# A change to a kernel

A Trainium2 kernel in Tile. Each change is traced through the code before it is run; then its result is given, and at the end why.

## The inputs

From the reference program:

~~~python
D_MODEL = 1024
BATCH = 1
SEQ = 512
DEPTH = 1
CHUNK = 64
Q_BLOCK = 128
PLE_DIM = 256
D_FF = 4 * D_MODEL
EPS = 1e-6
GLA_HEADS = 4
GLA_DK = D_MODEL // 16
GLA_DV = D_MODEL // 8
GLA_GATE_RANK = 16
GLA_TAU = 16.0
GLA_WIDTH = GLA_HEADS * GLA_DV
MLA_HEADS = 8
MLA_NOPE = 64
MLA_ROPE = 32
MLA_V = 64
MLA_QK = MLA_NOPE + MLA_ROPE
MLA_Q_RANK = 256
MLA_KV_RANK = 128
MLA_WIDTH = MLA_HEADS * MLA_V
ROPE_THETA = 10000.0
D_MIX = GLA_WIDTH + MLA_WIDTH
IN_SPLITS = (GLA_HEADS * GLA_DK, GLA_HEADS * GLA_DK, GLA_WIDTH, GLA_GATE_RANK,
             GLA_WIDTH, MLA_Q_RANK, MLA_KV_RANK, MLA_ROPE)
D_IN = (GLA_HEADS * GLA_DK * 2 + GLA_WIDTH * 2 + GLA_GATE_RANK
        + MLA_Q_RANK + MLA_KV_RANK + MLA_ROPE)
DEPTH_2 = 2
N_MIXERS = 2
POOL_WINDOWS = (2, 4, 8, 16)
POOL_GROUPS = len(POOL_WINDOWS)
POOL_GW = D_MODEL // POOL_GROUPS
N_HEADS = 16
HEAD_DIM = D_MODEL // N_HEADS
LEFT_CHUNKS = 8
BAND_CHUNKS = LEFT_CHUNKS + 1
BAND = BAND_CHUNKS * CHUNK
REL_CLIP = 256
def setup_inputs(seed=0):
    out = dict(first_inputs(seed))
    for name, value in second_inputs(seed + 1).items():
        if name != "x":
            out[name + "_2"] = value
    return out
def setup_inputs(seed=0):
    import zlib
    import numpy as np
    out = dict(_drawn_inputs(seed))
    spreads = {}
    factors = {'gla_gate_b': 2.862,
     'mla_q_norm': 5.756,
     'mla_kv_norm': 3.155,
     'qk_norm_q': 5.426,
     'qk_norm_k': 5.377,
     'ple_norm': 4.417,
     'b_ple_gate': 4.48,
     'mix_norm_2': 5.76,
     'ffn_norm_2': 4.712,
     'pool_b_2': 4.63,
     'attn_q_norm_2': 8.0,
     'attn_k_norm_2': 8.0,
     'attn_rel_bias_2': 8.0,
     'ffn_conv_b_2': 6.759}
    for name, (base, spread) in spreads.items():
        noise = np.random.default_rng([zlib.crc32(name.encode()), seed]).standard_normal(out[name].shape)
        drawn = base * np.exp(spread * noise) if base else spread * noise
        out[name] = __import__('jax').numpy.asarray(drawn.astype(out[name].dtype))
    for name, factor in factors.items():
        out[name] = (out[name] * factor).astype(out[name].dtype)
    return out
~~~

## The kernel

This version passes the check below. Parts that the changes do not touch are left out, as marked.

~~~python
from contextlib import ExitStack
import numpy as np
import concourse.bass as bass
import concourse.tile as tile
from concourse import mybir
from concourse._compat import with_exitstack
F32 = mybir.dt.float32
F32R = mybir.dt.float32r
I32 = mybir.dt.int32
AF = mybir.ActivationFunctionType
OP = mybir.AluOpType
AX = mybir.AxisListType
P = 128
T = 512
NT = T // P
# ... lines 16 to 21 left out
LEVELS = (64, 32, 16, 8, 4, 2, 1)
# ... lines 23 to 25 left out
RC1 = 6.28125
RC2 = 0.00193500518798828125
RC3 = TWO_PI - RC1 - RC2
MAGIC = 12582912.0
def groups(n, most):
    k = -(-n // most)
    size = [n // k + (i < n % k) for i in range(k)]
    at, out = 0, []
    for s in size:
        out.append(list(range(at, at + s)))
        at += s
    return out
QG1 = [1] * (FF1 // P // 4)
QG2 = [1] + [2] * (FF2 // P // 4 - 1) + [1] * 2
PHASES = (("b11", 0, True, "a11"), ("b21", 1, True, "a12"), ("n3", 2, True, "sum"), ("n2", 0, False, "sum"),
          ("n1", 0, False, "low"), ("b22", 0, False, "sum"), ("t4", 3, True, "a22"))
ORDER = (2, 0, 1, 3, 6, 4, 5)
LOADS = (("sum", 0, -3, (2,)), ("a11", 0, 1, ()), ("a12", 1, 2, ()), ("low", 2, 2.5, (3,)), ("a22", 3, 4, ()))
ADDED = {2: 3, 3: 1}
GIVEN = {0: "a11", 1: "a12", 4: "low", 5: "sum", 6: "a22"}
COLS = {}
ncol = 0
for _name, _n in (
    ("attn_norm", 8), ("mlp_norm", 8), ("ple_norm", 8), ("b_ple", 8), ("mix0", 8), ("mix1", 8), ("ffn0", 8),
    ("ffn1", 8), ("pool_b", 8), ("pool_s", 8), ("q_norm", 2), ("kv_norm", 1), ("mla_gq", 1), ("mla_gk", 1),
    ("att_gq", 1), ("att_gk", 1), ("cw0", 66), ("cw1", 66), ("cb0", 22), ("cb1", 22),
):
    COLS[_name] = ncol
    ncol += _n
class Pace:
    def __init__(self):
        self.free = dict.fromkeys(("tensor", "vector", "scalar", "gpsimd", "sync"), 0.0)
        self.ready, self.open, self.banks, self.table = {}, {}, [0.0] * 8, None
        self.mine, self.again, self.step = set(), set(), 0
    def allot(self, tile):
        self.ready[tile.tensor.name] = self.banks.pop(0)
        self.open[tile.tensor.name] = (0, 0.0)
    def give_up(self, n):
        for name in sorted(self.open, key=lambda k: self.open[k][0])[-n:]:
            self.banks.append(self.open.pop(name)[1])
    @staticmethod
    def size(x):
        return int(np.prod(x.shape[1:]))
    def note(self, engine, op, args, kw):
        aps = [x for x in list(args) + list(kw.values()) if hasattr(x, "tensor") and hasattr(x, "free_size")]
        outs = aps[:1] + ([kw["accum_out"]] if kw.get("accum_out") is not None else [])
        ins = aps[1:] + (aps[:1] if op == "copy_predicated" else [])
        n, m = self.size(outs[0]), max([self.size(x) for x in ins], default=0)
        if engine == "tensor":
            if op == "transpose":
                cost = 0.109
# ... lines 77 to 83 stand in the diff
            if any(n > 1 and x.free_size() == 1 for x in ins):
                cost += 0.063
        elif engine == "scalar":
            cost = 0.09 + n / 1190 + (0.093 if len(outs) > 1 or hasattr(kw.get("scale"), "tensor") else 0)
        elif op == "dma_start":
            cost = 1.0 if engine == "gpsimd" else outs[0].shape[0] * n * 4 / 360e3
        elif engine == "gpsimd":
            cost = 0.23 + 0.165 * n if kw.get("op") == OP.pow else 0.1 + n / (350 if ins else 1400)
        if engine == "scalar":
            f = next((str(x) for x in args if isinstance(x, mybir.ActivationFunctionType)), "")
            if any(f.endswith(x) for x in ("Exp", "Ln", "Sin", "Silu", "Sigmoid")) and f != self.table:
                self.table = f
                cost += 1.28
        needs = ins + [x for x in outs if x.tensor.name not in self.mine or engine != "tensor"]
        start = max([self.free[engine]] + [self.ready.get(x.tensor.name, 0.0) for x in needs])
        if engine == "tensor":
            self.mine.add(outs[0].tensor.name)
            if outs[0].tensor.name in self.again:
                start = max(start, self.open.get(outs[0].tensor.name, (0, 0.0))[1])
        self.free[engine] = start + cost
        self.step += 1
        if engine != "tensor":
            for x in ins:
                if x.tensor.name in self.open:
                    self.open[x.tensor.name] = (self.step, start + cost + 0.08)
        for x in outs:
            self.ready[x.tensor.name] = start + cost + (2.0 if engine == "sync" else 7.0 if op == "dma_start" else 0.08)
class Engine:
    def __init__(self, pace, name, real):
        self.pace, self.name, self.real = pace, name, real
    def __getattr__(self, op):
        call = getattr(self.real, op)
        def issue(*args, **kw):
            self.pace.note(self.name, op, args, kw)
            return call(*args, **kw)
        return issue
class Engines:
    def __init__(self, pace, nc):
        for name in pace.free:
            setattr(self, name, Engine(pace, name, getattr(nc, name)))
class Norm:
    def __init__(self, gain):
        self.gain, self.xs, self.acc, self.count = gain, [None] * KD, None, 0
        self.only, self.keep = gain in ("mlp_norm", "ffn0", "ffn1"), gain in ("ffn0", "ffn1")
        self.ms = self.r = self.R = None
        self.low, self.blocks = [None] * 4, {p[0]: [None] * 4 for p in PHASES}
        self.plain = False
    def has(self, k):
        return lambda: self.xs[k] is not None
    def has_r(self):
        return self.r is not None
    def has_row(self):
        return self.R is not None
class Quad:
    def __init__(self, src):
        self.src, self.tile, self.first, self.own, self.plain = src, {}, False, False, False
class Block:
    NS, N3, NSM = 59, 8, 48
    NW, NL = 4, 7
    AHEAD_M, AHEAD_A = (1, 1), (4, 2)
    SLACK = -0.1
# ... lines 145 to 151 stand in the diff
        self.pace = Pace()
        self.tc, self.nc, self.a = tc, Engines(self.pace, tc.nc), a
        self.sp = ctx.enter_context(tc.tile_pool(name="sp", bufs=1))
        self.pp = ctx.enter_context(tc.tile_pool(name="pp", bufs=1, space=bass.MemoryType.PSUM))
        ctx.enter_context(tc.manual_schedule())
        self.tasks, self.issued = [], 0
        self.units, self.loaded, self.ready_units = [], {}, {}
        self.n_load = self.n_split = self.n_use = self.n_free = 0
        self.banks = 0
        self.done, self.lazy, self.help, self.most = set(), self.LAZY[0], self.HELP[0], 3
    def spawn(self, gen, prio):
        self.issued += 1
        self.tasks.append([(prio, self.issued), gen, None])
        self.step(self.tasks[-1])
    def step(self, task):
        try:
            task[2] = next(task[1])
        except StopIteration:
            self.tasks = [u for u in self.tasks if u is not task]
    def drive(self):
        ready = self.pace.ready
        while self.tasks:
            for t in sorted(self.tasks, key=lambda t: t[0]):
                while callable(t[2]) and t[2]() and t in self.tasks:
                    self.step(t)
            able = [(max([ready.get(x.tensor.name, 0.0) for x in t[2]], default=0.0), t) for t in self.tasks
                    if not callable(t[2])]
            if not able:
                if any(callable(t[2]) and t[2]() for t in self.tasks):
                    continue
                assert not self.tasks, "tasks wait for each other"
                return
            now = self.pace.free["tensor"] + self.SLACK
            best = min([(t[0], t) for at, t in able if at <= now], default=None, key=lambda e: e[0])
            self.step(best[1] if best else min(able, key=lambda e: (e[0], e[1][0]))[1])
    def has(self, what):
        return lambda: what in self.done
    def room(self, most=None):
        most = self.ROOM if most is None else most
        return lambda: self.banks <= most
    def slot(self, name, dt=F32, shape=(P, T)):
        return self.sp.tile(list(shape), dt, tag="s2", bufs=self.NS, name=name)
    def slot3(self, name, dt=F32, shape=(P, 768)):
        return self.sp.tile(list(shape), dt, tag="s3", bufs=self.N3, name=name)
    def small(self, name, n, dt=F32):
        return self.sp.tile([P, 16], dt, tag="sm", bufs=self.NSM, name=name)[:, :n]
    def bank(self, name):
        self.banks += 1
        assert self.banks <= 8
        t = self.pp.tile([P, T], F32, tag="ps", bufs=8, name=name)
# ... lines 202 to 206 left out
    def col(self, name, i=0, rows=slice(0, P)):
        c = COLS[name] + i
        return self.cols[rows, c:c + 1]
    def plan_loads(self):
        self.loads, known = [], set()
        for n, u in enumerate(self.units):
            if not isinstance(u[0], str):
                self.loads.append((n, n, u[0], u[1], None, ()))
            elif u[1] not in known:
                known.add(u[1])
                for name, block, at, more in LOADS:
                    at = -5 if u[1].first and name == "sum" else at
                    self.loads.append((n + at, u[1], u[1].src[block], 1024, name, more))
# ... lines 220 to 238 left out
    def split_unit(self):
# ... lines 240 to 251 left out
        for cs in (slice(0, cols // 2), slice(cols // 2, cols)):
            nc.scalar.activation(h[:, cs], t[:, cs], AF.Copy)
            self.sub(l[:, cs], t[:, cs], h[:, cs].bitcast(F32))
# ... lines 255 to 273 left out
    def unit(self, *shape):
# ... lines 275 to 278 left out
        assert cols == shape[0] * shape[1], (cols, shape)
        self.got = tuple(t[:, :cols].rearrange("p (k n) -> p k n", k=shape[0]) for t in self.ready_units.pop(n))
# ... lines 281 to 284 left out
    def first(self, aps, **cost):
        p = self.pace
        n, at = p.size(aps[0]), max(p.ready.get(x.tensor.name, 0.0) for x in aps)
        done = {e: max(p.free[e], at) + c[0] + n * c[1] + c[2] for e, c in cost.items()}
# ... lines 289 to 292 left out
    def mul(self, out, a, b):
        e = self.first((out, a, b), vector=(0.07, 1 / 960, 0), gpsimd=(0.1, 1 / 430, self.help))
        getattr(self.nc, e).tensor_mul(out, a, b)
    def scaled(self, out, src, col):
        if self.first((out, src, col), vector=(0.13, 1 / 1920, 0), scalar=(0.18, 1 / 1190, self.TURN)) == "vector":
            self.nc.vector.tensor_scalar(out, src, col, None, op0=OP.mult)
        else:
            self.nc.scalar.activation(out, src, AF.Copy, scale=col)
    def copy(self, out, ps):
        if self.first((out, ps), vector=(0.07, 1 / 960, self.TURN), scalar=(0.09, 1 / 1190, 0)) == "vector":
            self.nc.vector.tensor_copy(out, ps)
        else:
            self.nc.scalar.activation(out, ps, AF.Copy)
    def mm3(self, out, a, b, start, stop):
        mm = self.nc.tensor.matmul
        mm(out, a[0], b[0], start=start, stop=False, skip_group_check=True)
        mm(out, a[0], b[1], start=False, stop=False, skip_group_check=True)
        mm(out, a[1], b[0], start=False, stop=stop, skip_group_check=True)
    def hilo(self, name, src, scale=None, rows=P, cols=T):
# ... lines 312 to 314 left out
        if scale is None:
            nc.scalar.activation(hh, src, AF.Copy)
            nc.vector.tensor_sub(ll, src, hh.bitcast(F32))
        else:
            nc.scalar.activation(hh, src, AF.Copy, scale=scale)
# ... lines 320 to 325 left out
    def fm(self, ps, unit, acts, at=0, n=None):
        n = n or unit[0].shape[1]
        for k in range(n):
            yield lambda: acts[k] is not None
            yield [*unit, *acts[k]]
            self.mm3(ps, (unit[0][:, at + k], unit[1][:, at + k]), acts[k], k == 0, k == n - 1)
# ... lines 332 to 345 left out
    def prep(self, norm, d, x, row=True):
# ... lines 347 to 349 left out
    def prep_blocks(self, norm, d, x, row=True):
        k, col = d % 4, self.col(norm.gain, d)
        L, R = slice(0, T // 2), slice(T // 2, T)
# ... lines 353 to 357 left out
    def blocks_low(self, norm, k, x, col, h, l):
        L, R = slice(0, T // 2), slice(T // 2, T)
# ... lines 360 to 371 left out
        self.nc.scalar.activation(h, n, AF.Copy, scale=col)
        self.nc.vector.scalar_tensor_tensor(l, n, col, h.bitcast(F32), op0=OP.mult, op1=OP.subtract)
        norm.blocks["n1"][k] = h, l
    def blocks_high(self, norm, k, x, col, h, l):
        nc = self.nc
        L, R = slice(0, T // 2), slice(T // 2, T)
# ... lines 378 to 383 left out
        nc.scalar.activation(n, x, AF.Copy, scale=col)
# ... lines 385 to 395 left out
        nc.scalar.activation(t[:, L], n[:, L], AF.Copy)
        nc.vector.tensor_sub(t[:, R], n[:, L], t[:, L].bitcast(F32))
        norm.blocks["t4"][k] = t[:, L], t[:, R]
    def square(self, norm, x, row=True, late=True):
# ... lines 400 to 409 left out
    def stats(self, norm, row):
# ... lines 411 to 415 left out
        ps = self.bank("pst")
        for j in range(NT):
            nc.tensor.matmul(ps[:, j:j + 1], norm.acc[:, j * P:(j + 1) * P], self.ones[:, :1], start=True, stop=True,
                             skip_group_check=True)
# ... lines 420 to 428 left out
        for j in range(NT):
            if late:
                nc.scalar.activation(dg[:, j * P:(j + 1) * P], self.ident, AF.Copy, scale=norm.r[:, j:j + 1])
# ... lines 432 to 436 left out
        ps = self.bank("psr")
        nc.tensor.matmul(ps, self.ones, dg, start=True, stop=True)
        R = self.slot("R")
        nc.scalar.activation(R, ps, AF.Copy)
        self.free()
        norm.R = R
    def add_to(self, m, ps, after):
        yield lambda: self.x[m] is not None
        yield [ps, self.x[m]]
        if after == self.store and m == KD - 1:
            for cs in (slice(0, T // 2), slice(T // 2, T)):
                self.nc.vector.tensor_add(self.x[m][:, cs], self.x[m][:, cs], ps[:, cs])
                self.nc.sync.dma_start(self.a["out"][m][:, cs], self.x[m][:, cs])
# ... lines 450 to 456 left out
    def units_mix(self):
        a = self.a
        u = [(a["w_ckv"][0], 1024), (a["w_cq"][0], 1024), (a["w_cq"][1], 1024), (a["w_misc"][0], 512)]
        for ft in range(2):
            u += [(a["w_gqk"][i], 1024) for i in (ft, 2 + ft)]
            u += [(a[w][i], 1024) for w in ("w_gv", "w_gr") for i in (2 * ft, 2 * ft + 1)]
        out = [(a["w_out"][i], 1024) for i in range(8)]
        return u + out
    def mix_start(self, norm):
# ... lines 466 to 473 left out
        ps = self.bank("warm")
# ... lines 475 to 515 left out
        def later():
# ... lines 517 to 521 left out
            nc.vector.tensor_mul(self.gkc[:96], self.col("mla_gq", rows=slice(0, 96)),
                                 self.col("mla_gk", rows=slice(0, 96)))
            yield from self.rope_tables(pi, inv)
        return later()
    def rope_tables(self, pi, inv):
# ... lines 527 to 545 left out
        for i, key in enumerate("qk"):
            t = self.slot("rope" + key)
            for m, src in enumerate((c, s)):
                dst = t[:, m * 128:(m + 1) * 128].rearrange("p (j h i) -> p j h i", j=NT, h=2)
                g = self.rows[:, 128 + 32 * i:160 + 32 * i].rearrange("p (h i) -> p h i", h=2)
                sv = src.rearrange("p (j i) -> p j i", j=NT)
                for h in range(2):
                    v.tensor_mul(dst[:, :, h, :], sv, g[:, None, h, :].to_broadcast([P, NT, 16]))
            self.rope[key] = (t[:, :128].rearrange("p (j n) -> p j n", j=NT), t[:, 128:256].rearrange("p (j n) -> p j n", j=NT))
        self.done.add("rope")
    def latent(self, i, ps, norm):
# ... lines 557 to 562 left out
        else:
            t = self.slot("misc")
            s.activation(t[:48], ps[:48], AF.Copy)
# ... lines 566 to 572 left out
    def lat_stats(self, norm):
        nc, v = self.nc, self.nc.vector
        ps = self.bank("pls")
        for g, tiles in enumerate((self.lat[:1], self.lat[1:])):
            for j in range(NT):
                for i, t in enumerate(tiles):
                    nc.tensor.matmul(ps[:, g * NT + j:g * NT + j + 1], t[2][:, j * P:(j + 1) * P], self.ones[:, :1],
                                     start=i == 0, stop=i == len(tiles) - 1, skip_group_check=True)
# ... lines 581 to 598 left out
    def rotate(self, out, src, tab, j, n):
        v = self.nc.vector
        C, S = (t[:, j] if j is not None else t for t in tab)
# ... lines 602 to 604 left out
        if j is not None:
            C = C[:, None, :].to_broadcast([P, n, 32])
            S = S[:, None, :].to_broadcast([P, n, 32])
# ... lines 608 to 611 left out
    def mla(self, norm):
# ... lines 613 to 615 left out
        yield [t[2] for t in self.lat]
# ... lines 617 to 619 left out
        ps = self.bank("pkr")
# ... lines 621 to 626 left out
        v.tensor_mul(ks, ps[:, :128].rearrange("p (j i) -> p j i", j=NT), norm.r[:, :, None].to_broadcast([P, NT, 32]))
# ... lines 628 to 634 left out
        vm, km = [None] * NT, [self.slot3("km", shape=(P, 8, 96)) for j in range(NT)]
        qm = [self.slot3("qm", shape=(P, 8, 96)) for j in range(NT)]
        qscale = [self.small("qs", 8) for j in range(NT)]
        parts = [0]
        def keys(j, pk, pv):
# ... lines 640 to 643 left out
            s.activation(vm[j], pv, AF.Copy, scale=self.f[:, j:j + 1])
# ... lines 645 to 654 left out
            v.tensor_mul(km[j][:, :, :64], pk.rearrange("p (h i) -> p h i", h=8), ck[:, :, None].to_broadcast([P, 8, 64]))
            self.free()
            v.tensor_mul(km[j][:, :, 64:], krot[:, j, None, :].to_broadcast([P, 8, 32]),
                         rk[:, :, None].to_broadcast([P, 8, 32]))
            parts[0] += 1
        def queries(g, j, ps):
            hs = slice(4 * g, 4 * g + 4)
            yield [ps]
            s.activation(qm[j][:, hs], ps[:, :384].rearrange("p (h i) -> p h i", h=4), AF.Copy)
# ... lines 664 to 693 left out
        def heads():
            for pr in range(4):
# ... lines 696 to 698 left out
                for h in (2 * pr, 2 * pr + 1):
                    for src, sc in ((qm, None), (km, self.gkc[:96])):
# ... lines 701 to 706 left out
                        if sc is None:
                            s.activation(t, ps[:96], AF.Copy)
                        else:
                            s.activation(t, ps[:96], AF.Copy, scale=sc)
# ... lines 711 to 718 left out
    def attend(self, pr, vals, scale, bias, name, ahead, scored):
# ... lines 720 to 724 left out
        def tile_of_queries(t):
            n = (t + 1) * P
            yield self.room(5)
            yield [t for e in qk for pair in e for t in pair]
            pss = [self.bank(name + "sc") for h in range(2)]
            qs = slice(t * P, (t + 1) * P)
# ... lines 731 to 737 left out
            nb, sums, rs = (self.small(name + x, 2) for x in ("nb", "su", "rs"))
# ... lines 739 to 766 left out
            v.reciprocal(rs, sums)
            for h in range(2):
                self.scaled(pts[h][:, :n], pts[h][:, :n], rs[:, h:h + 1])
# ... lines 770 to 785 left out
            for u in side:
                for k in range(u + 1):
                    for h in range(2):
                        nc.tensor.matmul(ob[h * 64:(h + 1) * 64, u * P:(u + 1) * P], vals(k, h),
                                         turned[u][h][:, k * P:(k + 1) * P], start=k == 0, stop=k == u,
                                         skip_group_check=True)
                del turned[u]
            count[1] += len(side)
        def finish():
            yield lambda: count[1] == NT
            yield [ob]
            self.att[pr] = self.hilo("om", ob)
            self.free()
        for t in (3, 2, 1, 0):
            yield lambda: count[0] - count[1] < ahead and count[0] - count[2] < scored
# ... lines 801 to 804 left out
    def gla_inputs(self, norm, ft):
        v = self.nc.vector
        def finish(i, ps):
# ... lines 808 to 815 left out
            (self.gk if i else self.gq)[ft] = t
# ... lines 817 to 821 left out
            yield from self.fm(ps, unit, norm.xs)
            self.used(ps)
            self.spawn(finish(i, ps), 0)
    def gla_values(self, norm, ft):
        v, s = self.nc.vector, self.nc.scalar
        for which in range(2):
            yield self.room(self.ROOM - 1)
            pss = [self.bank("pgv") for b in range(2)]
            yield from self.tm(norm.xs, pss)
            yield norm.has_r
            dst = [self.slot("gg" if which else "vg") for b in range(2)]
            for j in range(NT):
                cs = slice((j % 2) * 256, (j % 2 + 1) * 256)
                s.activation(dst[j // 2][:, cs], pss[j // 2][:, cs], AF.Silu if which else AF.Copy, scale=norm.r[:, j:j + 1])
            self.free(2)
            if which:
                for t in dst:
                    t4 = t.rearrange("p (h i) -> p h i", h=4)
                    self.mul(t4, t4, self.rows[:, None, :128].to_broadcast([P, 4, 128]))
                self.gg[ft] = dst
            else:
                self.vg[ft] = dst
    def gla_gate(self):
        nc, v, s = self.nc, self.nc.vector, self.nc.scalar
        yield lambda: self.gl is not None
        zs = []
        for b in range(2):
            yield self.room(6)
            yield [self.gl, self.w2]
            ps = self.bank("pz")
            for c in range(2):
                j = 2 * b + c
                nc.tensor.matmul(ps[:, c * 256:(c + 1) * 256], self.gl[32:49, j * P:(j + 1) * P], self.w2[32:49],
                                 start=True, stop=True, skip_group_check=True)
            yield [ps]
            na, z = self.slot("na"), self.slot("lz")
            s.activation(na, ps, AF.Abs)
            v.tensor_scalar(z, ps, 0.0, None, op0=OP.min)
            self.free()
            zs.append((na, z))
        self.gl = None
        for na, z in zs:
            s.activation(na, na, AF.Exp, scale=-1.0)
        for na, z in zs:
            s.activation(na, na, AF.Ln, bias=self.ones[:, :1])
        la = []
        for na, z in zs:
            yield [na, z]
            v.tensor_sub(z, z, na)
            yield [z]
            h, l = self.slot("lah", F32R), self.slot("lal", F32R)
# ... lines 873 to 886 stand in the diff
        yield [qk]
        pd = self.bank("pd")
        for j in range(NT):
            nc.tensor.matmul(pd[:, 2 * j:2 * j + 2], qk[:, j * P:(j + 1) * P], self.halves, start=True, stop=True,
                             skip_group_check=True)
        diag = self.small("diag", 8)
        v.tensor_copy(diag, pd[:, :8])
        self.free()
        del qk
        dec, sct, out = {}, {}, []
# ... lines 897 to 903 stand in the diff
                    yield self.room(7)
                    yield [h, l, self.gla_m[i]]
                    ps = self.bank("pe")
                    nc.tensor.matmul(ps[:, :n], h, self.gla_m[i][:, :n], start=True, stop=False)
                    nc.tensor.matmul(ps[:, :n], l, self.gla_m[i][:, :n], start=False, stop=True)
                    e = self.slot("dec")
                    s.activation(e[:, :n], ps[:, :n], AF.Exp)
                    self.free()
                    es.append(e)
                q, k, kk = gq[:, js], gk[:, js], []
# ... lines 914 to 930 stand in the diff
                self.mul(c[:, P:2 * P], es[2][:, P:2 * P], k)
                v.tensor_copy(c[:, 2 * P:2 * P + 1], es[2][:, P - 1:P])
                dec[j] = kk, c
        def scores():
            for j in range(NT):
                yield lambda: j in dec and len(sct) < self.SCT
                sc = self.slot("sct")
                self.mul(sc[:, :2 * P].rearrange("p (h t) -> p h t", h=2), self.ident[:, None, :].to_broadcast([P, 2, P]),
                         diag[:, 2 * j:2 * j + 2, None].to_broadcast([P, 2, P]))
# ... lines 940 to 951 stand in the diff
                        v.copy_predicated(
                            sc[:, :2 * P].rearrange("p (c n a b) -> p c n a b", c=2, a=2, b=hb)[:, :, :, 1, :],
                            mk[:, None].to_broadcast([P, 2, 64 // hb, hb]),
                            ps[:, at:at + P].rearrange("p (c n b) -> p c n b", c=2, b=hb))
                    self.free()
                sct[j] = sc
                self.scored += 1
        def finish(b, ou):
            yield lambda: self.gg[ft] is not None
            yield [ou]
            sq = self.slot("osq")
            s.activation(sq, ou, AF.Square)
            yield [sq]
            ss = self.small("oss", 4)
            v.tensor_reduce(ss, sq.rearrange("p (h i) -> p h i", h=4), axis=AX.X, op=OP.add)
            v.tensor_scalar(ss, ss, 1.0 / 128, EPS, op0=OP.mult, op1=OP.add)
            ro = self.power("ro", ss, 4)
            yield [ro]
            on = self.slot("on")
            for hd in range(4):
                hs = slice(hd * P, (hd + 1) * P)
                v.scalar_tensor_tensor(on[:, hs], ou[:, hs], ro[:, hd:hd + 1], self.gg[ft][b][:, hs], op0=OP.mult, op1=OP.mult)
            yield self.room(7)
            yield [on]
            og = self.og[2 * ft:2 * ft + 2]
            ps = self.bank("pot")
            for h in range(2):
                for c in range(2):
                    nc.tensor.transpose(ps[:, h * 256 + c * P:h * 256 + (c + 1) * P], on[:, c * 256 + h * P:c * 256 + (h + 1) * P],
                                        self.ident)
            bs = slice(b * 256, (b + 1) * 256)
            for h in range(2):
                s.activation(og[h][0][:, bs], ps[:, h * 256:(h + 1) * 256], AF.Copy)
            for h in range(2):
                v.tensor_sub(og[h][1][:, bs], ps[:, h * 256:(h + 1) * 256], og[h][0][:, bs].bitcast(F32))
            self.free()
            out.append(b)
            if len(out) == 2:
                self.done.add(f"gla{ft}")
        self.spawn(decays(), self.PG + ft)
        self.spawn(scores(), self.PG + ft)
        yield lambda: self.vg[ft] is not None
        states = [self.slot("state") for i in range(2)]
        for t in states:
            nc.gpsimd.memset(t[:, :2 * P], 0.0)
        for h in range(2):
            self.og.append((self.slot("ogh", F32R), self.slot("ogl", F32R)))
        for j in range(NT):
            state, new = states[j % 2], states[(j + 1) % 2]
            yield lambda: j in sct
            c = dec.pop(j)[1]
            vs = [self.vg[ft][j // 2][:, (j % 2) * 256 + h * P:(j % 2) * 256 + (h + 1) * P] for h in range(2)]
# ... lines 1004 to 1014 left out
            for h in range(2):
                hs = slice(h * P, (h + 1) * P)
                nc.tensor.matmul(ps[:, hs], sct[j][:, hs], vs[h], start=h == 0, stop=False, skip_group_check=True)
            if j:
                nc.tensor.matmul(ps[:, :2 * P], c[:, :P], state[:, :2 * P], start=False, stop=True, skip_group_check=True)
# ... lines 1020 to 1026 left out
            if j + 1 < NT:
# ... lines 1028 to 1030 left out
                for h in range(2):
                    nc.tensor.matmul(ps[h * 64:(h + 1) * 64, :P], kd[:, h * 64:(h + 1) * 64], vs[h], start=True, stop=True,
                                     skip_group_check=True)
                for h in range(2):
                    rs, hs = slice(h * 64, (h + 1) * 64), slice(h * P, (h + 1) * P)
                    if j:
                        v.scalar_tensor_tensor(new[rs, hs], state[rs, hs], c[rs, 2 * P:2 * P + 1], ps[rs, :P], op0=OP.mult,
                                               op1=OP.add)
                    else:
                        v.tensor_copy(new[rs, hs], ps[rs, :P])
                self.free()
    def part_out(self, acts, after=lambda m: None):
        n = len(acts)
        for u in range(n):
            yield from self.unit(8, 128)
            unit = self.got
            for i in range(8 // n):
                yield self.room()
                ps = self.bank("pw")
                yield from self.fm(ps, unit, acts, i * n, n)
                if i == 8 // n - 1:
                    self.used(ps)
                self.spawn(self.add_to(8 // n * u + i, ps, after), 0)
    def load_x(self, name):
        tiles = [self.slot(name) for d in range(KD)]
        for d in range(KD):
            self.nc.sync.dma_start(tiles[d], self.a["xT"][d])
        return tiles
    def mix(self, norm, after):
        self.att = [None] * 4
        self.lat, self.kr_raw, self.gl, self.wu = [None] * 3, None, None, None
        self.gq, self.gk, self.vg, self.gg, self.og, self.la = [None] * 2, [None] * 2, [None] * 2, [None] * 2, [], None
        later = self.mix_start(norm)
        self.spawn(self.splitter(), 0)
        self.spawn(later, 4)
        self.spawn(self.mla_weights(), 5)
        self.spawn(self.mla(norm), self.PM)
        self.spawn(self.gla_gate(), self.PG)
        for ft in range(2):
            self.spawn(self.gla(ft), self.PG + ft)
        for i in range(4):
            n = 128 if i < 3 else 64
            yield from self.unit(8, n)
            unit = self.got
            yield self.room()
            ps = self.bank("pl")
            yield from self.fm(ps if i < 3 else ps[:64], unit, norm.xs)
            self.used(ps)
            self.spawn(self.latent(i, ps, norm), 0)
        for ft in range(2):
            yield from self.gla_inputs(norm, ft)
            yield from self.gla_values(norm, ft)
        norm.xs = unit = None
        self.x = [None] * KD
        def load():
            last = self.freed_by[-1]
            for d in range(KD):
                yield [last]
                self.x[d] = last = self.slot("x")
                self.nc.sync.dma_start(last, self.a["xT"][d])
        self.spawn(load(), 1)
        yield lambda: None not in self.att[:2] and "gla0" in self.done
        yield from self.part_out(self.og[:2] + self.att[:2])
        yield self.has("gla1")
# ... lines 1095 to 1101 stand in the diff
        q, left = -1, sum(sizes)
        for g, n in enumerate(sizes):
            for i in range(n):
                left -= 1
                if q < 0:
                    order.append((q, 0))
                    units += plain
                elif q in more:
                    quads[q].plain = True
                    for at in (2, 3, 0, 1):
                        order.append((q, at))
                        units.append((quads[q].src[at], 1024))
                else:
                    most = 0 if q == 0 else -(-len(wait) // (n - i)) if left else len(wait) - 2
                    quads[q].first, quads[q].own = q == (0 in more), q == 0 or left + most == 0
                    for at, ph in enumerate(ORDER):
                        order.append((q, ph))
                        units.append(("quad", quads[q], ph))
                        for _ in range(((5, 2, 6, 3) if i and q > 1 + (0 in more) else (5, 6, 4, 3))[:min(most, len(wait))].count(at)):
                            order.append(wait[0][:2])
                            units.append(wait.pop(0)[2])
                q += 1
            for w in wait:
                order.append(w[:2])
                units.append(w[2])
            wait = [("down", (g, u), x) for u, x in enumerate(downs[g])]
        for w in wait:
            order.append(w[:2])
            units.append(w[2])
        return units, order, quads
    def first_tiles(self, norm, take, acts):
        yield self.room(3)
        ps = [self.bank("pf") for w in range(4)]
        for u in range(4):
            yield from self.unit(8, P)
            unit = self.got
            for k in range(2 * u, 2 * u + 2):
                yield lambda: norm.xs[k] is not None
                for w in range(4):
                    yield [*unit, *norm.xs[k]]
                    i = 4 * (k % 2) + w
                    self.mm3(ps[w], (unit[0][:, i], unit[1][:, i]), norm.xs[k], k == 0, k == KD - 1)
            self.used(ps[3])
        self.spawn(self.first_out(norm, ps, take, acts), -2)
    def first_out(self, norm, ps, take, acts):
        rows = [[self.slot3("qr")[:, :T] for w in range(2)] for r in range(2)]
        yield norm.has_row
        for w in range(4):
            yield [ps[w], norm.R]
            take(rows[w // 2][w % 2], ps[w], norm.R)
            self.free()
            if w % 2:
                self.spawn(self.finish(acts, rows, w // 2, 0), -1)
    def plain_row(self, norm, ps, take, acts, rows, r, at):
# ... lines 1156 to 1161 left out
        self.spawn(self.finish(acts, rows, r, at), -1)
    def quads(self, norm, order, quads, sizes, last, after, take, finish, late=None):
# ... lines 1164 to 1168 left out
        ps = quad = rows = None
        for what, i in order:
# ... lines 1171 to 1178 left out
            if quads[what].plain:
                at = what + 1 - group.index(group[what + 1])
# ... lines 1181 to 1193 left out
                if i % 2:
                    self.spawn(self.plain_row(norm, ps, take, acts[group[what + 1]], rows, i // 2, at), -2)
# ... lines 1196 to 1204 left out
            if quad is None:
                if late is not None and what == sum(sizes) - 2:
                    self.spawn(late(), 5)
                ps, quad = [None] * 5, {"norm": norm, "take": take, "rows": [None, None], "left": [2, 2],
                                        "acts": acts[group[what + 1]], "at": what + 1 - group.index(group[what + 1])}
# ... lines 1210 to 1230 left out
    def quad_step(self, i, ps, quad, own):
        s, v = self.nc.scalar, self.nc.vector
        yield [ps[4 if i == 5 and own else PHASES[i][1]]]
        if i in (0, 3, 4):
            name = {0: "c1", 3: "u2", 4: "u4"}[i]
            t = self.slot(name)
            s.activation(t, ps[0], AF.Copy)
# ... lines 1238 to 1271 left out
    def quad_row(self, quad, r, half, src):
# ... lines 1273 to 1277 left out
        cs = slice(half * T // 2, (half + 1) * T // 2)
        for w in range(2):
            quad["take"](quad["rows"][r][w][:, cs], src[:, w * (T // 2):(w + 1) * (T // 2)], norm.R[:, cs])
        quad["left"][r] -= 1
        if quad["left"][r] == 0:
            self.spawn(self.finish(quad["acts"], quad["rows"], r, quad["at"]), -1)
# ... lines 1284 to 1294 left out
    def units_mlp(self):
        a = self.a
        at, downs = 0, []
        for n in QG1:
            downs.append([(a["w_down"][at + i], 1024) for i in range(4 * n)])
            at += 4 * n
# ... lines 1301 to 1303 left out
    def mlp(self, norm, after):
# ... lines 1305 to 1307 left out
        def finish(acts, rows, r, i):
            for w in range(2):
# ... lines 1310 to 1314 left out
                s.activation(h, z, AF.Copy)
# ... lines 1316 to 1323 left out
        ps = self.bank(name)
# ... lines 1325 to 1333 left out
        tiles = [self.slot("pin") for d in range(2)]
# ... lines 1335 to 1339 left out
    def project(self):
        proj = [None] * KD
        def keep(m, ps):
            yield [ps]
            proj[m] = self.slot("proj")
            self.nc.scalar.activation(proj[m], ps, AF.Copy)
# ... lines 1346 to 1379 left out
    def pool(self, norm, after):
# ... lines 1381 to 1394 left out
        def keep(g, b, ps):
            yield [ps]
            for c in range(2):
                s.activation(us[2 * b + c][g // 2][:, (g % 2) * 256:(g % 2 + 1) * 256], ps[:, c * 256:(c + 1) * 256], AF.Copy)
            self.free()
            kept[0] += 1
        for u in range(2):
            yield from self.unit(4, 256)
            unit = self.got
            for gg in range(2):
                g = 2 * u + gg
                yield norm.has(2 * g + 1)
                for b in range(2):
# ... lines 1408 to 1410 left out
                    for c in range(2):
                        js = slice((2 * b + c) * P, (2 * b + c + 1) * P)
                        for k in range(2):
                            x = norm.xs[2 * g + k]
                            self.mm3(ps[:, c * 256:(c + 1) * 256], (x[0][:, js], x[1][:, js]),
                                     (unit[0][:, gg * 2 + k], unit[1][:, gg * 2 + k]), k == 0, k == 1)
# ... lines 1417 to 1429 left out
        for m in range(KD):
# ... lines 1431 to 1434 left out
            for j in range(NT):
                n = PW if j < NT - 1 else P
                nc.tensor.matmul(ps[:, j * P:j * P + n], us[j][m // 4][:, (m % 4) * P:(m % 4 + 1) * P],
                                 pmat(m // 2, j == 0)[:, :n], start=j == 0, stop=j == NT - 1, skip_group_check=True)
            self.spawn(finish(m, ps), 0)
    def units_ffn(self, L):
        a = self.a
        at, downs = 0, []
        for n in QG2:
            downs.append([(a[f"w_fo{L}"][at + i], 1024) for i in range(2 * n)])
            at += 2 * n
# ... lines 1446 to 1449 left out
    def ffn(self, L, norm, after):
        v, s = self.nc.vector, self.nc.scalar
        cw = [lambda i, t=t: self.col(f"cw{L}", t * 22 + i) for t in range(3)]
        def finish(acts, rows, r, i):
# ... lines 1454 to 1469 left out
            for w, b in enumerate(gates.pop((i, id(acts)))):
                y = rows[0][w]
                yield [b, y]
                self.mul(y, y, b)
# ... lines 1474 to 1476 left out
        yield from self.quads(norm, *self.order["ffn", L], QG2, 2, after, self.mul, finish)
# ... lines 1478 to 1485 left out
    def attention(self, norm, after):
        nc, v, s = self.nc, self.nc.vector, self.nc.scalar
        self.att, self.qk, self.va, self.heads, self.free_heads = [None] * 8, {}, {}, {}, 2
        gc = self.small("agc", 1)
        v.scalar_tensor_tensor(gc, self.col("att_gq"), 8.0, self.col("att_gk"), op0=OP.mult, op1=OP.mult)
        ex, half = [], (slice(0, 64), slice(64, P))
        def heads():
            for pr in range(8):
# ... lines 1494 to 1497 left out
                kk = None
                for h in range(2):
                    nc.gpsimd.memset(ql[h][half[1 - h]].bitcast(F32), 0.0)
                for w in range(2):
# ... lines 1502 to 1507 left out
                    if w == 0:
                        for h, o in ((0, 0), (1, 1), (0, 1), (1, 0)):
                            s.activation(qh[h][half[o]], ps[half[h]], AF.Copy)
                        for h in range(2):
                            v.tensor_sub(ql[h][half[h]], ps[half[h]], qh[h][half[h]].bitcast(F32))
                    else:
                        kk = [self.slot("akk", F32R) for h in range(2)]
                        for h in range(2):
                            s.activation(kk[h][half[h]], ps[half[h]], AF.Copy, scale=gc[half[h]])
                        for h in range(2):
                            v.scalar_tensor_tensor(kk[h][half[1 - h]], ps[half[h]], gc[half[h]],
                                                   kk[h][half[h]].bitcast(F32), op0=OP.mult, op1=OP.subtract)
                    self.free()
                self.heads[pr] = [[(qh[h], kk[h]), (ql[h], kk[h])] for h in range(2)]
        def norms(g, w, b, ps):
# ... lines 1523 to 1525 left out
            if w == 0:
                s.activation(t, ps, AF.Copy)
# ... lines 1528 to 1533 left out
            v.tensor_add(ssv, ssv, ex[0][:, 2 * b:2 * b + 2, None].to_broadcast([P, 2, 4]))
            c = self.power("ac", ss, 8)
            if w:
                yield [c]
                v.tensor_mul(t.rearrange("p (h i) -> p h i", h=8), ps.rearrange("p (h i) -> p h i", h=8),
                             c[:, :, None].to_broadcast([P, 8, 64]))
                self.free()
            self.qk[g, w, b] = (t, c)
        def keep(g, b, ps):
# ... lines 1543 to 1548 left out
            for c in range(2):
                cs = slice(c * 256, (c + 1) * 256)
                s.activation(t[:, cs], ps[:, cs], AF.Copy, scale=norm.r[:, 2 * b + c:2 * b + c + 1])
# ... lines 1552 to 1580 left out
        yield lambda: None not in self.att[:4]
        yield from self.part_out(self.att[:4])
        yield lambda: None not in self.att[:6]
        yield from self.part_out(self.att[4:6])
        yield lambda: None not in self.att
        yield from self.part_out(self.att[6:], after)
        self.att = self.va = self.qk = None
    QUADS = ("mlp", "ffn0", "ffn1")
    STAGES = ("mix", "mlp", "ple", "pool", "ffn0", "att", "ffn1")
    GAIN = dict(mix="attn_norm", mlp="mlp_norm", ple="ple_norm", pool="mix0", ffn0="ffn0", att="mix1", ffn1="ffn1")
    def everything(self, stages):
        nc, a = self.nc, self.a
        units = dict(mix=self.units_mix, mlp=self.units_mlp, ple=self.units_ple, pool=self.units_pool,
                     ffn0=lambda: self.units_ffn(0), att=self.units_att, ffn1=lambda: self.units_ffn(1))
# ... lines 1595 to 1611 left out
        nc.scalar.activation(warm, self.ones[:, :1], AF.Copy)
        self.spawn(self.main(stages), 9)
        self.drive()
    def main(self, stages):
        run = dict(mix=self.mix, mlp=self.mlp, ple=self.ple, pool=self.pool, att=self.attention,
                   ffn0=lambda *x: self.ffn(0, *x), ffn1=lambda *x: self.ffn(1, *x))
        rows = dict(pool=False, att=False)
# ... lines 1619 to 1646 left out
def pack_fm(w, kts):
    k, m = w.shape
    t = w.reshape(k // P, P, m // P, P)[kts]
    return np.ascontiguousarray(t.transpose(2, 1, 0, 3)).reshape(m // P, P, len(kts) * P)
def pack_tm(w, n=512, ks=2):
    k, m = w.shape
# ... lines 1653 to 1660 left out
def pack_quads(w):
    k, q = w.shape[:2]
# ... lines 1663 to 1667 left out
def pack_downs(w, tiles, sizes):
    at, parts = 0, []
    for n in sizes:
        parts.append(list(range(at, at + n * tiles)))
        at += n * tiles
    return pack_parts(w, parts)
def decay_matrix():
    j, i = np.arange(P)[:, None], np.arange(P)[None, :]
    out = []
    for h in LEVELS:
# ... lines 1678 to 1682 left out
def level_mask():
    s = np.arange(P)[:, None]
    out = []
    for h in LEVELS:
# ... lines 1687 to 1700 left out
def lay_out(x, p, positions, attn_norm, w_in, gla_gate_w2, gla_gate_b, gla_out_norm, mla_q_norm, mla_w_uq, mla_kv_norm,
# ... lines 1702 to 1710 left out
    gq, gk, gv, gl, gr, cq, ckv, kr = np.split(w, np.cumsum([256, 256, 512, 16, 512, 256, 128]), axis=1)
# ... lines 1712 to 1715 left out
    o["w_gqk"] = np.concatenate([pack_fm(gq, all8), pack_fm(gk, all8)])
# ... lines 1717 to 1732 left out
        both = np.stack([w.reshape(DM, -1, 2, P) for w in (ffn_w_val_2[L], ffn_w_gate_2[L])], 2)
# ... lines 1734 to 1751 left out
    ):
        t = columns(np.ascontiguousarray(val))
        cols[:, COLS[name]:COLS[name] + t.shape[1]] = t
# ... lines 1755 to 1760 left out
def kernel(**inputs):
# ... lines 1762 to 1766 left out
    for name, a in laid.items():
        arrays[f"in_{name}"] = a
        aps[name] = nc.dram_tensor(f"in_{name}", a.shape, mybir.dt.from_np(a.dtype), kind="ExternalInput").ap()
    aps["out"] = nc.dram_tensor("out_0_dram", (KD, P, T), F32, kind="ExternalOutput").ap()
# ... lines 1771 to 1775 left out
~~~

## The check

Each version is built for the chip and then run in the instruction-level simulator with its race detector on. The run must end, and the outputs must be finite and agree with the reference within bounds. A version can fail by a data race, a semaphore race, a deadlock, NaN or inf, wrong values, a read of memory that it has not written, or a refusal by the build. The simulator fills memory that was never written with NaN and refuses most reads of bytes that still belong to an earlier tile. Tile gives a tile its slot at its first write; tiles of one tag take their slots in the order in which the code first writes them, while other ready work may be reordered; a deadlock over slots is found when the kernel is built. The race detector takes semaphore waits and drains, with what follows from them, as order. Queue order serves between TensorE's matmuls and transposes, except in the row-tile case below; on another engine it does not order a compute instruction's write after an earlier compute instruction's read, whatever the distance. It also counts as data races, when nothing orders them, two engines on one PSUM bank and 32-partition quadrant, reads included; two matmuls from different row tiles of one tiling mode into one bank and quadrant; and two Pool instructions in which different Q7 cores both read or both write the same 16 partitions, the cores being counted from each operand's start partition. A wait on an engine's compute instruction covers its earlier compute instructions. Most reads of SBUF or PSUM bytes last written under another tensor's name are refused, padding included.

## Change 1, to the kernel above

~~~diff
--- before.py
+++ after.py
@@ -77,7 +77,7 @@
             elif ins[0].dtype == F32R:
                 cost = max(0.054, n / 2400)
             else:
-                cost = max(0.214, n / 600) * (0.5 if outs[0].shape[0] == 64 else 1)
+                cost = max(0.109, n / 600) * (0.5 if 64 in (outs[0].shape[0], ins[0].shape[0]) else 1)
         elif engine == "vector":
             fast = op in ("tensor_copy", "tensor_scalar") and all(x.space == "SB" or "SB" in str(x.space) for x in aps)
             cost = 0.068 + (m if op == "tensor_reduce" else n) / (1920 if fast else 960)
@@ -145,7 +145,7 @@
     ROOM = 6
     PM, PG = 2, 3
     LAZY = 3, 2
-    DEC, SCT = 1, 1
+    DEC, SCT = 2, 1
     LATE = 2.0
     HELP, TURN = (0.0, 1e3), 1.0
     def __init__(self, ctx, tc, a):
@@ -873,14 +873,11 @@
             s.activation(h, z, AF.Copy, scale=1.0 / 16)
             v.scalar_tensor_tensor(l, z, 1.0 / 16, h.bitcast(F32), op0=OP.mult, op1=OP.subtract)
             la.append((h, l))
-        self.qpad = [self.slot("gqt") for i in range(2)]
-        for t in self.qpad:
-            nc.gpsimd.memset(t, 0.0)
         self.la, self.scored = la, 0
     def gla(self, ft):
         nc, v, s = self.nc, self.nc.vector, self.nc.scalar
         yield lambda: self.la is not None and self.gq[ft] is not None and self.gk[ft] is not None
-        gq, gk, qpad = self.gq[ft], self.gk[ft], self.qpad
+        gq, gk = self.gq[ft], self.gk[ft]
         qk = self.slot("qk")
         self.mul(qk, gq, gk)
         yield self.room(7)
@@ -897,7 +894,7 @@
         def decays():
             for j in range(NT):
                 js = slice(j * P, (j + 1) * P)
-                yield lambda: self.scored == NT * ft + j and len(dec) < self.DEC
+                yield lambda: self.scored >= NT * ft + j - 1 and len(dec) < self.DEC
                 h, l = (t[:, (j % 2) * 256 + ft * P:(j % 2) * 256 + ft * P + P] for t in self.la[j // 2])
                 es = []
                 for i, n in enumerate((512, 384, 256)):
@@ -914,17 +911,12 @@
                 for i, n in enumerate((4, 3)):
                     yield [es[i]]
                     ev = es[i][:, :n * P].rearrange("p (l t) -> p l t", l=n)
-                    b = self.slot("gkt")
-                    self.mul(b[:, :n * P].rearrange("p (l t) -> p l t", l=n), ev, k[:, None, :].to_broadcast([P, n, P]))
-                    kk.append(b)
-                    for l_ in range(n):
-                        hb = LEVELS[4 * i + l_]
-                        ev = es[i][:, l_ * P:(l_ + 1) * P].rearrange("p (n a b) -> p n a b", a=2, b=hb)[:, :, 1, :]
-                        qv = q.rearrange("p (n a b) -> p n a b", a=2, b=hb)[:, :, 1, :]
-                        for c in range(2):
-                            rs = slice(c * 64, c * 64 + 64)
-                            dst = qpad[i][rs, l_ * P + c * 64:l_ * P + c * 64 + 64].rearrange("p (n b) -> p n b", b=hb)
-                            self.mul(dst, ev[rs], qv[rs])
+                    pair = []
+                    for name, x in (("gkt", k), ("gqt", q)):
+                        b = self.slot(name)
+                        self.mul(b[:, :n * P].rearrange("p (l t) -> p l t", l=n), ev, x[:, None, :].to_broadcast([P, n, P]))
+                        pair.append(b)
+                    kk.append(pair)
                 yield [es[2]]
                 c = self.slot("gcd")
                 self.mul(c[:, :P], es[2][:, :P], q)
@@ -940,12 +932,15 @@
                 kk = dec[j][0]
                 for i, ls in enumerate((range(4), range(4, 7))):
                     yield self.room(6)
-                    yield [qpad[i], kk[i]]
+                    yield kk[i]
                     ps = self.bank("plv")
                     for l in ls:
-                        cs = slice((l - 4 * i) * P, (l - 4 * i + 1) * P)
-                        nc.tensor.matmul(ps[:, cs], kk[i][:, cs], qpad[i][:, cs], start=True, stop=True,
-                                         skip_group_check=True)
+                        cs, at = slice((l - 4 * i) * P, (l - 4 * i + 1) * P), (l - 4 * i) * P
+                        for c in range(2):
+                            rs = slice(c * 64, c * 64 + 64)
+                            qv = kk[i][1][rs, cs].rearrange("p (n a b) -> p n a b", a=2, b=LEVELS[l])[:, :, 1, :]
+                            nc.tensor.matmul(ps[:, at + c * 64:at + c * 64 + 64], kk[i][0][rs, cs], qv, start=True, stop=True,
+                                             skip_group_check=True)
                     for l in ls:
                         hb, at = LEVELS[l], (l - 4 * i) * P
                         mk = self.mask[:, l * 64:(l + 1) * 64].rearrange("p (n b) -> p n b", b=hb)
@@ -1095,7 +1090,7 @@
         yield from self.part_out(self.og[2:])
         yield lambda: None not in self.att
         yield from self.part_out(self.att[2:], after)
-        self.att = self.og = self.gg = self.vg = self.gq = self.gk = self.la = self.qpad = None
+        self.att = self.og = self.gg = self.vg = self.gq = self.gk = self.la = None
     @staticmethod
     def units_quads(plain, src, downs, sizes, more=()):
         quads, units, order, wait = [Quad(src[4 * i:4 * i + 4]) for i in range(sum(sizes) - 1)], [], [], []
~~~

### Trace

1. The diff, hunk by hunk.
- `Pace.note`: the estimated cost of a plain fp32 matmul changes. Only the order in which tasks are stepped is touched.
- `DEC` goes from 1 to 2: two entries may stand in `dec`. Pool tag `s2` (59 slots) is touched.
- `gla_gate`: the two `qpad` tiles and their GpSimd memsets are removed.
- `gla`: the name `qpad` is dropped.
- `decays`: the gate becomes `self.scored >= NT * ft + j - 1`.
- `decays`: a full `gqt` tile [128, n·128] is made per `i`, beside `gkt`; `kk[i]` becomes a pair.
- `scores`: one matmul per level becomes two, over partitions 0:64 and 64:128, both into bank `plv` (tag `ps`), columns `at + c*64`.
- `mix`: the reset of `self.qpad` is dropped.

2. The cost estimate. `cost` feeds `self.free` and `self.ready`, which `drive` uses to pick the next task. It enters no operand. For the new matmuls `ins[0].shape[0]` is 64 and n is 64, so the cost is max(0.109, 0.107) × 0.5 = 0.0545. Issue order may shift; values do not.

3. The removed memsets. The zeros in `qpad` made the old 128-row contraction see one head per column half. Does anything still read them? The new matmul contracts over `rs` only, 64 rows, so no zeros are needed. The waits between the writes into `qpad` and the matmuls reading it go with the block; both sides are gone.

4. Who writes `gqt` before its first read? `self.mul(b[:, :n * P]..., ev, x[:, None, :].to_broadcast([P, n, P]))` writes all 128 partitions, columns 0:512 for i = 0 and 0:384 for i = 1. The reads use `cs`: l = 0 gives 0:128, l = 3 gives 384:512, l = 4 gives 0:128, l = 6 gives 256:384. All lie inside the written range. `ev` comes from `es[0][:, :512]` and `es[1][:, :384]`, written by the Exp activation with n = 512 and 384. `mul` may land on VectorE or GpSimd; all operands are SBUF and start at partition 0, which is legal for both.

5. Values and shapes of the new matmul. `qv` is `kk[i][1][rs, cs]` viewed as (n a b) with a = 1 picked. For l = 0, b = 64: n = 1, columns 64:128, 64 elements. For l = 3, b = 8: n = 8, 64 elements. For l = 6, b = 1: n = 64, step 2, 64 elements. The output `ps[:, at + c*64 : at + c*64 + 64]` is [128, 64]; the stationary operand `kk[i][0][rs, cs]` is [64, 128]. Entry (s, c·64 + m) is the sum over p in `rs` of gkt[p, s] · ev[p, m'] · q[p, m'], the same product the old code formed through `dst = ev[rs] * qv[rs]` with zeros elsewhere. `copy_predicated` reads `ps[:, at:at + P]` as (c n b), which matches the column order. The arithmetic is unchanged.

6. The written-bits. Every new matmul has `start=True, stop=True`. The Trainium skill, "PSUM — Partial Sum Buffer", states that such a matmul clears the bits of the whole bank on the quadrants it writes but leaves the data, and overwrites its own columns. Nothing accumulates in `plv`, and the eight (i = 0) or six (i = 1) column ranges are disjoint, so earlier results stay readable.

7. The two row halves and the bank. The matmuls are run by hand for j = 0, i = 0, one `ps = self.bank("plv")`:
- l = 0, c = 0: operands on partitions 0:64, output partitions 0:128, columns 0:64.
- l = 0, c = 1: operands on partitions 64:128, output partitions 0:128, columns 64:128.
- l = 1, c = 0: partitions 0:64, columns 128:192; c = 1: partitions 64:128, columns 192:256.
- l = 3, c = 1: partitions 64:128, columns 448:512.

The tile is [128, 512] fp32, 2048 bytes per partition, one bank. The Trainium skill, "TensorE: Matmul & The Clock Gate", states that the row of the tile position follows the partition at which the operands start, and that matmuls in distinct row groups run concurrently. So c = 0 is row tile 0 and c = 1 is row tile 64, both of shape 64 × 128, one tiling mode. Both write all four quadrants of the same bank.

8. Is there an order between c = 0 and c = 1? They are neighbours on TensorE with no instruction between them in `for c in range(2)`. Their column ranges are disjoint and neither reads what the other writes. Both operands of both come from the same two tiles, `gkt` and `gqt`, so any semaphore wait for the producers is met at the first matmul and does not involve the first matmul's completion. No drain or wait is written in the loop; `skip_group_check=True` names the accumulation group, not an order. What remains is queue order, and the check excludes queue order across row tiles and counts two matmuls from different row tiles of one mode into one bank and quadrant as a race. The PSUM page gives the hardware ground: different row tiles must not access one bank at once, and disjoint columns do not help. The matmuls into `ps[h * 64:(h + 1) * 64, :P]` elsewhere differ in output partitions, that is in column tile and quadrant, and are another case. The pair at ft = 0, j = 0, l = 0 is a data race, and it recurs for all 7 levels, 4 values of j and both ft.

9. The looser gate. For ft = 0: j = 0 needs `scored >= -1`, j = 1 needs `>= 0`, j = 2 `>= 1`, j = 3 `>= 2`. For ft = 1, j = 0 needs `>= 3`, j = 3 needs `>= 6`; by then ft = 0 supplies up to 4 and ft = 1 its own. The `>=` cannot be overshot as `==` could. `len(dec) < 2` is released by `dec.pop(j)`, after `j in sct`. With `qpad` gone no tile that `decays` writes is shared between trips, so running ahead overwrites nothing. The `scores` loop reads `dec[j][0]` before `sct[j]` is set, hence before the pop.

10. Slots of tag `s2`. Before: 2 `qpad`, plus 2 `gkt`, 1 `gcd` per entry, plus 3 `dec` tiles in the making. After: 5 tiles per entry, two entries per ft, and the two ft may overlap by a trip, so some 5 to 10 more tiles are live at the peak against 59 slots. Bytes are fixed by `bufs=self.NS`. The number of other live tiles depends on lines left out, so a slot deadlock at build can be neither shown nor excluded. PSUM use is still guarded by `self.room(7)` and `self.room(6)`.

11. Weighing. The row-tile pair of steps 7 and 8 is present on every schedule, since the two matmuls are emitted back to back into one bank. A slot deadlock (step 10) or a builder refusal of the strided moving operand would come earlier but is only possible and rests on nothing printed. Values, initialisation and written-bits close in steps 4 to 6. The forecast is a failure by a PSUM bank race at the first `plv` bank.

Verdict before the run: it fails with a data race (chance of passing: 7 in 100).

### Result

The version failed with a data race.

~~~text
PsumBankConflict: PSUM bank conflict (core 0): PE WRITE(plv_1150) and the earlier PE WRITE(plv_1150) both use PSUM bank 0, partitions 0-31, and nothing orders them: the earlier instruction is PE instruction #440 and engine PE is only synchronized with PE instructions through #389. PSUM collision: two Tensor Engine matmuls from different row tiles (stationary operands at SBUF partitions 0 and 64, tiling mode 64x128) write the same PSUM bank quadrant (partitions 0-127 and 0-127) without ordering. The PE array runs different row tiles of one tiling mode concurrently; on trn2 this is NRT error 1004 (PSUM_COLLISION) at 4 or more fp32 columns per matmul and silently wrong sums at 1-2 columns.
Prior Instruction I-1151 :  PE Matmult wait:S[Pool_49]>=29 out=[dt.float32@plv_1150_set:[[512, 128], [1, 64]]] in=[dt.float32@gqt_1099_set+64:[[512, 64], [1, 64]], dt.float32@gkt_1097_set:[[512, 64], [1, 128]]] start_tensor_calc=True stop_tensor_calc=True tile_size=(64, 128) tile_position=(0, 0) 
Current Instruction I-1152 :  PE Matmult out=[dt.float32@plv_1150_set+64:[[512, 128], [1, 64]]] in=[dt.float32@gqt_1099_set+32832:[[512, 64], [1, 64]], dt.float32@gkt_1097_set+32768:[[512, 64], [1, 128]]] start_tensor_calc=True stop_tensor_calc=True tile_size=(64, 128) tile_position=(64, 0) 
~~~

## Trying a fix

Steps 7 and 8 found it: I-1151 at tile position (0, 0) and I-1152 at (64, 0) write columns 0:64 and 64:128 of `plv_1150`, unordered (PE is synchronized only through #389, the earlier is #440). Each row tile needs its own bank; `room(6)` already leaves two.

~~~diff
--- before.py
+++ after.py
@@ -934,5 +934,5 @@
                     yield self.room(6)
                     yield kk[i]
-                    ps = self.bank("plv")
+                    ps = [self.bank("plv") for c in range(2)]
                     for l in ls:
                         cs, at = slice((l - 4 * i) * P, (l - 4 * i + 1) * P), (l - 4 * i) * P
@@ -940,14 +940,15 @@
                             rs = slice(c * 64, c * 64 + 64)
                             qv = kk[i][1][rs, cs].rearrange("p (n a b) -> p n a b", a=2, b=LEVELS[l])[:, :, 1, :]
-                            nc.tensor.matmul(ps[:, at + c * 64:at + c * 64 + 64], kk[i][0][rs, cs], qv, start=True, stop=True,
+                            nc.tensor.matmul(ps[c][:, at + c * 64:at + c * 64 + 64], kk[i][0][rs, cs], qv, start=True, stop=True,
                                              skip_group_check=True)
                     for l in ls:
                         hb, at = LEVELS[l], (l - 4 * i) * P
                         mk = self.mask[:, l * 64:(l + 1) * 64].rearrange("p (n b) -> p n b", b=hb)
-                        v.copy_predicated(
-                            sc[:, :2 * P].rearrange("p (c n a b) -> p c n a b", c=2, a=2, b=hb)[:, :, :, 1, :],
-                            mk[:, None].to_broadcast([P, 2, 64 // hb, hb]),
-                            ps[:, at:at + P].rearrange("p (c n b) -> p c n b", c=2, b=hb))
-                    self.free()
+                        for c in range(2):
+                            v.copy_predicated(
+                                sc[:, c * P:(c + 1) * P].rearrange("p (n a b) -> p n a b", a=2, b=hb)[:, :, 1, :],
+                                mk,
+                                ps[c][:, at + c * 64:at + c * 64 + 64].rearrange("p (n b) -> p n b", b=hb))
+                    self.free(2)
                 sct[j] = sc
                 self.scored += 1
~~~

Every matmul into one `plv` tile now starts at the same partition, so queue order serves. A reused bank waits for the VectorE reads of its last tenant. From at most 6 banks the count reaches 8, and `free(2)` returns both without a yield between. Each copy covers one head with [128, 64 // hb, hb] on all operands. The risks are the shifted issue order, slots of tag `s2`, and a fault elsewhere that the first one hid; they weigh little. Chance of passing: 86 in 100.

The patched version passed the check.

The pass confirms that one bank per row tile removes the conflict, with `DEC` 2, the `>=` gate and the 64-row matmuls kept; the patched version was not run on a chip. The patch cures the fault. It gives up one more PSUM bank per group, with half of each unused for `i` = 0 and more than half for `i` = 1, and doubles the `copy_predicated` calls, from 7 to 14 per `j`. The try takes `room(6)` to leave two banks, but `yield kk[i]` stands between that test and the two `bank` calls, and another task may take a bank there. The pass shows only that `assert self.banks <= 8` held in this issue order.

## Why change 1 failed

Different row tiles of one tiling mode must not write one bank and quadrant without synchronization; the message and the Trainium skill, "PSUM — Partial Sum Buffer", agree. The page reports error 1004 from 4 fp32 columns per matmul. These write 64, so a chip would be harmed too (not run). Before the change, one 128-row matmul against the zero-padded `qpad` protected these lines.

The trace in hindsight. Steps 7 and 8 decided it and hold. One statement is too narrow: step 1 says that the cost change touches only the order in which tasks are stepped, but `first` also reads `p.free` and `p.ready`, so it can change the engine that `mul`, `scaled` and `copy` pick. This has no part in the fault.

Step 10 rested on left-out lines, and "some 5 to 10 more tiles" was a guess. The failing version built and reached simulation, which settles both doubts of step 11: no slot deadlock and no refusal of the strided operand. The patched version keeps `DEC` at 2, the looser gate and the strided 64-row matmuls, and its pass bears out the product of step 5 and the gate of step 9. The race had stopped the first run before the values could be compared. Step 6's eight and six column ranges are now four and three in each of two banks, with the same argument.

To carry over. When a change splits a 128-row matmul into matmuls whose operands start at different partitions, check whether they write the same PSUM bank and quadrant with no synchronization between them; disjoint columns and TensorE queue order do not separate row tiles of one tiling mode.
